# A change to a kernel

A Trainium2 kernel in raw Bass. Each change is traced through the code before it is run; then its result is given, and at the end why.

## The inputs

From the reference program:

~~~python
D_MODEL = 1024
BATCH = 1
SEQ = 512
DEPTH = 1
DEC_BATCH = 1
DEC_SEQ = 64
PAST_LEN = 256
CHUNK = 64
Q_BLOCK = 128
A_QK_DIM = 64
A_V_DIM = 2 * A_QK_DIM
A_HEADS = D_MODEL // 256
A_WIDTH = A_HEADS * A_V_DIM
B_DIM = 64
B_HEADS = D_MODEL // 128
B_WIDTH = B_HEADS * B_DIM
MIX_WIDTH = A_WIDTH + B_WIDTH
IN_SPLITS = [A_WIDTH, 2 * A_WIDTH, 3 * A_WIDTH, 3 * A_WIDTH + B_WIDTH, 3 * A_WIDTH + 2 * B_WIDTH]
IN_COLS = 3 * A_WIDTH + 3 * B_WIDTH
N_EXPERTS = 64
TOP_K = 6
N_GROUPS = 8
TOPK_GROUPS = 4
EXPERTS_PER_GROUP = N_EXPERTS // N_GROUPS
D_EXPERT = D_MODEL // 4
D_SHARED = D_MODEL // 4
ROUTED_SCALE = 2.5
EPS = 1e-6
NEG_INF = -1e30
kernel_name = "hymba_diffattn_stickbreak_moe_adaln_stream_step"
_drawn_inputs = setup_inputs
def setup_inputs(seed: int = 0) -> dict:
    key = jax.random.key(seed)
    ks = jax.random.split(key, 26)
    f32 = jnp.float32
    nrm = lambda k, shape, s: jax.random.normal(k, shape, f32) * s
    d = D_MODEL
    return {
        'x_prompt': nrm(ks[0], (BATCH, SEQ, d), 1.0),
        'x_sample': nrm(ks[1], (DEC_BATCH, DEC_SEQ, d), 1.0),
        'cache_a_k': nrm(ks[2], (DEPTH, DEC_BATCH, PAST_LEN, A_HEADS, 2 * A_QK_DIM), 1.0),
        'cache_a_v': nrm(ks[3], (DEPTH, DEC_BATCH, PAST_LEN, A_HEADS, A_V_DIM), 1.0),
        'cache_b_k': nrm(ks[4], (DEPTH, DEC_BATCH, PAST_LEN, B_HEADS, B_DIM), 1.0),
        'cache_b_v': nrm(ks[5], (DEPTH, DEC_BATCH, PAST_LEN, B_HEADS, B_DIM), 1.0),
        'c_prompt': nrm(ks[6], (BATCH, d), 1.0),
        'c_sample': nrm(ks[7], (DEC_BATCH, d), 1.0),
        'w_ada': nrm(ks[8], (DEPTH, d, 6 * d), 0.5 * d ** -0.5),
        'b_ada': nrm(ks[9], (DEPTH, 6 * d), 0.02),
        'w_in': nrm(ks[10], (DEPTH, d, IN_COLS), d ** -0.5),
        'lam_params': nrm(ks[11], (DEPTH, 4, A_QK_DIM), 0.1),
        'g_sub_a': 1.0 + nrm(ks[12], (DEPTH, A_V_DIM), 0.02),
        'g_sub_b': 1.0 + nrm(ks[13], (DEPTH, B_DIM), 0.02),
        'w_out': nrm(ks[14], (DEPTH, MIX_WIDTH, d), MIX_WIDTH ** -0.5),
        'w_router': nrm(ks[15], (DEPTH, d, N_EXPERTS), d ** -0.5),
        'b_router': nrm(ks[16], (DEPTH, N_EXPERTS), 0.01),
        'w_gate': nrm(ks[17], (DEPTH, N_EXPERTS, d, D_EXPERT), d ** -0.5),
        'w_up': nrm(ks[18], (DEPTH, N_EXPERTS, d, D_EXPERT), d ** -0.5),
        'w_down': nrm(ks[19], (DEPTH, N_EXPERTS, D_EXPERT, d), D_EXPERT ** -0.5),
        'w_shared_gate': nrm(ks[20], (DEPTH, d, D_SHARED), d ** -0.5),
        'w_shared_up': nrm(ks[21], (DEPTH, d, D_SHARED), d ** -0.5),
        'w_shared_down': nrm(ks[22], (DEPTH, D_SHARED, d), D_SHARED ** -0.5),
        'g_final': 1.0 + nrm(ks[23], (d,), 0.02),
    }
def setup_inputs(seed=0):
    import zlib
    import numpy as np
    out = dict(_drawn_inputs(seed))
    spreads = {}
    factors = {'cache_b_k': 3.176, 'g_sub_a': 4.39, 'g_sub_b': 3.524, 'g_final': 2.908}
    for name, (base, spread) in spreads.items():
        noise = np.random.default_rng([zlib.crc32(name.encode()), seed]).standard_normal(out[name].shape)
        drawn = base * np.exp(spread * noise) if base else spread * noise
        out[name] = __import__('jax').numpy.asarray(drawn.astype(out[name].dtype))
    for name, factor in factors.items():
        out[name] = (out[name] * factor).astype(out[name].dtype)
    return out
~~~

## The kernel

This version passes the check below. Parts that the changes do not touch are left out, as marked.

~~~python
from contextlib import ExitStack
import concourse.bass as bass
from concourse import mybir
F32 = mybir.dt.float32
I32 = mybir.dt.int32
U32 = mybir.dt.uint32
ALU = mybir.AluOpType
ACT = mybir.ActivationFunctionType
AX = mybir.AxisListType.X
P = 128
D = 1024
KC = D // P
TP, TS = 512, 64
T = TP + TS
TH = T // 2
NT = TP // P + 1
# ... lines 17 to 20 left out
DB = 64
NE, NG, EG = 64, 8, 8
# ... lines 23 to 29 left out
NI = NE + T * TOPK // SLOT
# ... lines 31 to 34 left out
def build(nc, x_prompt, x_sample, cache_a_k, cache_a_v, cache_b_k, cache_b_v, c_prompt, c_sample, w_ada, b_ada,
# ... lines 36 to 38 left out
    with ctx:
        sem = lambda name: ctx.enter_context(nc.semaphore(name))
        N_ARENA = 53000
        arena = ctx.enter_context(nc.sbuf_tensor("arena", [P, N_ARENA], F32))
        bank = [ctx.enter_context(nc.psum_tensor(f"bank{i}", [P, 512], F32)) for i in range(8)]
# ... lines 44 to 48 left out
        def at(base, *shape, dt=F32):
            n = 1
            for s in shape:
                n *= s
            v = arena[:, base:base + n]
            if dt != F32:
                v = v.bitcast(dt)
            if len(shape) == 2:
                v = v.rearrange("p (a b) -> p a b", b=shape[1])
            elif len(shape) == 3:
                v = v.rearrange("p (a b c) -> p a b c", b=shape[1], c=shape[2])
            return v
# ... lines 61 to 64 left out
        a_att = take(KC * T * 2 + KC * PAST + NT * D + PT * D)
        a_tmp = take(7168)
        X = at(a_x, NT, D)
        HT = at(a_h, KC, T)
        OA = at(a_h, NT, D)
        RING = [at(a_ring + 4096 * i, KC, 512) for i in range(3)]
        QT = at(a_att, KC, T)
        OT = QT
        a_kt = a_att + KC * T
        KT = at(a_kt, KC, T)
        a_ckt = a_kt + KC * T
        CKT = at(a_ckt, KC, PAST)
        a_v = a_ckt + KC * PAST
        V = at(a_v, NT, D)
        XN = V
        CV = at(a_v + NT * D, PT, D)
        BIAS = at(a_tmp, HA, 512)
        KO = [at(a_tmp + o, 512) for o in (2048, 2560, 3072, 5632, 6144, 6656)]
        CK = at(a_tmp + 3584, PT, D)
        a_keep = take(1536)
        SE = [at(a_tmp + 3584, 2, 512), at(a_tmp + 4608, 2, 512), at(a_keep, 2, 512)]
        JUNK = SE[2].rearrange("p a b -> p (a b)")
        WT = at(a_tmp + 5632, 2, 512)
        LK = at(a_tmp, 2, 1536)
        LS = at(a_tmp + 6144, 3, P)
        AT = at(a_tmp + 3072, 2, 1536)
        H2S = at(a_tmp, NT, D)
        SA = at(a_keep, 2, T)
# ... lines 93 to 95 left out
        DN = [at(a_att + 4096 + 2048 * i, 2, D) for i in (3, 0, 1, 2)] + [at(a_tmp + 5120, 2, D)]
# ... lines 97 to 101 left out
        HG = [at(a_tmp + 512 * i, 512) for i in range(2)]
        YO = [at(a_tmp + 1024 + 512 * i, 512) for i in range(2)]
        HGT = at(a_tmp + 2048, 4, 2, SLOT)
        HGS = at(a_tmp + 2560, 512)
        SI = at(a_tmp + 4224, P)
        AC = at(a_tmp + 4352, P)
        AE = at(a_tmp + 4480, 2, SLOT)
        G1 = at(a_tmp + 5120, 2, D)
        G2 = at(a_tmp + 5120, 2, D)
        GF = at(a_tmp + 3200, D)
        IDENT = at(take(P), P)
# ... lines 113 to 117 left out
        CT = at(take(KC * 32), KC, 32)
# ... lines 119 to 121 left out
        ADA_AT = [a_att + FIRST * i for i in range(5)] + [a_v + NT * D, a_tmp + FIRST, a_tmp + 2 * FIRST]
        ADA = [at(b, FIRST) for b in ADA_AT]
        MOD = at(take(96), 48, 2)
        WR = at(take(KC * NE), KC, NE)
# ... lines 126 to 146 left out
        def rt(*shape, dt=F32):
# ... lines 148 to 151 left out
            assert r0[0] <= a_tmp
            return at(r0[0] - n, *shape, dt=dt)
        SC = rt(NT, NE)
        SEL = rt(NT, NE)
        G8 = rt(NT * NG, 8)
        GS = rt(NT, 12)
        GTOP = rt(NT, 8)
        GREP = rt(NT, 8)
        GOUT = rt(NT, 12)
        KEEP = rt(NT, NG)
        NEGK = rt(NT, NG)
        SELX = rt(NT, NE + 2)
        ETOP = rt(NT, 8)
# ... lines 165 to 171 stand in the diff
        RDEN = rt(NT)
        NB_I = rt(NE, dt=I32)
        NB_J = rt(NE, dt=I32)
        NB = rt(NE)
        ZE = rt(NE)
        INC = rt(NE)
        STF = rt(NE + 2)
        SB = rt(NE)
        SL = rt(NT, NE)
        S8 = rt(NT, 8)
        SIDX = rt(NT, 8, dt=I32)
# ... lines 183 to 193 left out
        EJ = at(a_tmp + 4736, TOPK, NE)
        DIAG = at(a_tmp + 2048, 2, YP, P)
        YB = [[(0, at(a_ring, TOPK, D))],
              [(0, at(a_ring + 6144, TOPK, D))],
              [(0, at(a_att, TOPK, D))],
              [(0, at(a_att + 6144, 4, D)), (4, at(a_tmp, 2, D))],
# ... lines 200 to 204 left out
        h2_rows = nc.dram_tensor("h2_rows", (T, D), F32, kind="Internal").ap()
        y_rows = nc.dram_tensor("y_rows", (T * YK, D), F32, kind="Internal").ap()
# ... lines 207 to 215 left out
        sq_done, ms_ready, rs_ready, xn_ready = map(sem, ("sq_done", "ms_ready", "rs_ready", "xn_ready"))
        tr_done, tr_dve, tr_act = map(sem, ("tr_done", "tr_dve", "tr_act"))
# ... lines 218 to 228 left out
        lt_done, lt_evac, logit_done, sc_ready, h2t_done, h2_evac = map(sem, ("lt_done", "lt_evac", "logit_done", "sc_ready", "h2t_done", "h2_evac"))
# ... lines 230 to 278 left out
        def _(sp):
# ... lines 280 to 290 left out
            for g, parts in enumerate(groups):
                if g == G_IN + 3:
                    sp.wait_ge(ada_done, ADA_FIRST)
                    sp.dma_start(WR, kp(w_router[0])).then_inc(router_ld, 16)
# ... lines 295 to 316 left out
            sp.wait_ge(tr_done, 27)
# ... lines 318 to 359 left out
            for t in range(NT):
                sp.wait_ge(y_ready, t + 1)
                r = ROWS[t]
                dst = y_prompt[0, t * P:t * P + P, :] if t < 4 else y_sample[0]
                sp.dma_start(dst, X[0:r, t, :]).then_inc(y_stored, 16)
            sp.wait_ge(y_stored, 16 * NT)
        @block.gpsimd
        def _(pool):
# ... lines 368 to 372 left out
            pool.memset(IDENT, 0.0)
# ... lines 374 to 378 left out
            pool.affine_select(out=IDENT, in_=IDENT, compare_op=ALU.not_equal, fill=1.0, base=0, pattern=[[-1, P]], channel_multiplier=1)
# ... lines 380 to 384 left out
            for a, (kp_o, ks_o, vp_o, vs_o) in enumerate(((ak_p, ak_s, av_p, av_s), (bk_p, bk_s, bv_p, bv_s))):
# ... lines 386 to 389 left out
                c = slice(512 * a, 512 * a + 512)
                pool.dma_start(vp_o[0, 0].rearrange("(t p) h d -> p t (h d)", p=P), V[:, 0:4, c]).then_inc(new_stored, 16)
                pool.dma_start(vs_o[0, 0].rearrange("s h d -> s (h d)"), V[0:TS, 4, c]).then_inc(new_stored, 16)
                for t in range(NT):
                    u = NT * a + t
                    pool.wait_ge(kb_evac, u + 1)
                    dst = kp_o[0, 0, t * P:t * P + P] if t < 4 else ks_o[0, 0]
                    pool.dma_start(dst.rearrange("s h d -> s (h d)"), KO[u % 6][0:ROWS[t], :]).then_inc(ko_stored[u % 6], 16)
# ... lines 398 to 400 left out
            def later_logs(h):
                if h:
                    pool.wait_ge(p_done, 3 * h)
                else:
                    for b, c in enumerate((2, 2, 2, 2, 1, 1)):
# ... lines 406 to 409 left out
                pool.tensor_tensor(LS[:, 0, :], lk[:, ZO[2] + P:ZO[2] + 2 * P], lk[:, ZO[3]:ZO[3] + P], ALU.add).then_inc(ls_ready, 1)
                pool.wait_ge(lk_ready, 3 * h + 2)
                pool.wait_ge(ls_ready, 2 * h + 1)
                pool.tensor_tensor(LS[:, 1, :], lk[:, ZO[1] + P:ZO[1] + 2 * P], lk[:, ZO[2]:ZO[2] + P], ALU.add)
                pool.tensor_tensor(LS[:, 2, :], lk[:, ZO[1] + 2 * P:ZO[1] + 3 * P], LS[:, 0, :], ALU.add).then_inc(ls_ready, 1)
# ... lines 415 to 438 left out
            pool.wait_ge(tr_done, 27)
            pool.wait_ge(logit_done, 1)
# ... lines 441 to 457 left out
            def gather(i, x, column):
# ... lines 459 to 461 left out
                pool.indirect_dma_start(HG[x], None, h2_halves, bass.IndirectOffsetOnAxis(ap=ICUR[:, x:x + 1], axis=0),
                                        bounds_check=2 * T - 1, oob_is_err=False).then_inc(gathered[x], 16)
            def scatter(i, x):
# ... lines 465 to 467 left out
                pool.indirect_dma_start(y_halves, bass.IndirectOffsetOnAxis(ap=ICUR[:, 2 + x:3 + x], axis=0), YO[x], None,
                                        bounds_check=2 * T * YK - 1, oob_is_err=False).then_inc(scattered[x], 16)
# ... lines 470 to 472 left out
            for x in range(2):
                pool.indirect_dma_start(y_halves, bass.IndirectOffsetOnAxis(ap=IDX[:, 1, 0:1], axis=0), YO[x], None,
                                        bounds_check=2 * T * YK - 1, oob_is_err=False).then_inc(scattered[x], 16)
# ... lines 476 to 493 left out
                pool.tensor_tensor(RS[:, t:t + 1], SS[:, t:t + 1], HALF[:, 0, 0:1], ALU.pow).then_inc(fin_rs, 1)
            pool.wait_ge(new_stored, 64)
            for b, c in enumerate((2, 2, 2, 2, 1, 1)):
                pool.wait_ge(ko_stored[b], 16 * c)
        @block.tensor
        def _(pe):
            def back(src, r, b):
                for k in range(KC):
                    last = pe.transpose(bank[b + k // 4][0:r, (k % 4) * P:(k % 4 + 1) * P], src(k), IDENT)
                return last
            def turn_chunk(src, k):
# ... lines 505 to 517 stand in the diff
                    last = pe.transpose(bank[4][:, k * TS:k * TS + TS], src[0:TS, 4, k * P:k * P + P], IDENT[0:TS, 0:TS])
                last.then_inc(tr_done, 1)
# ... lines 520 to 525 stand in the diff
                for k in range(KC):
                    q = k % 4
                    last = pe.matmul(bank[6][32 * q:32 * q + 32, :], CT[:, k, :], RING[g % 3][:, k, :], start=(k < 4), stop=(k >= 4),
                                     tile_position=(0, 32 * q))
                last.then_inc(ada_done, 1)
            def ada_first(k):
                pe.wait_ge(ada_ld[k], 16)
                for q in range(ADA_FIRST):
                    last = pe.matmul(bank[6][32 * q:32 * q + 32, :], CT[:, k, :], ADA[k][:, 512 * q:512 * q + 512], start=(k == 0), stop=(k == KC - 1),
                                     tile_position=(0, 32 * q))
                if k == KC - 1:
                    last.then_inc(ada_done, ADA_FIRST)
            def ada_turn_first():
                pe.wait_ge(mr_ready, ADA_FIRST)
                for m in range(4):
                    last = pe.matmul(bank[6][:, 0:32].rearrange("p (q m s) -> p q m s", m=4, s=2)[:, :, m, :], MR[:, m * P:m * P + P],
                                     IDENT.rearrange("p (q s) -> p q s", s=32)[:, :, 0:2], start=True, stop=True)
# ... lines 543 to 548 left out
            def wide(w, src, m, a, b, chunk=None):
                for k in range(KC):
# ... lines 551 to 553 left out
                    pe.matmul(bank[a][:, 0:TH], lw, src[:, k, 0:TH], start=(k == 0), stop=(k == KC - 1))
                    last = pe.matmul(bank[b][:, 0:TH], lw, src[:, k, TH:T], start=(k == 0), stop=(k == KC - 1))
# ... lines 556 to 558 left out
            pe.transpose(bank[7][:, 0:66], SMALL[0:66, :], IDENT[0:66, 0:66]).then_inc(small_t, 1)
# ... lines 560 to 562 left out
            pe.wait_ge(xn_ready, NT)
            for k in range(4):
                turn_chunk(XN, k)
            ada_first(4)
            ada_first(5)
            turn(XN, 0, begun=4)
# ... lines 569 to 574 left out
            turned(0)
            def keys_back(a, t):
# ... lines 577 to 585 left out
                for m in range(4):
                    last = pe.transpose(b[0:r, m * P:m * P + P], KT[:, 4 * a + m, t * P:t * P + r], IDENT)
# ... lines 588 to 590 left out
            for n in range(6):
# ... lines 592 to 596 left out
                for t in range(NT if n % 3 == 2 else 4):
                    if n % 3 < 2:
# ... lines 599 to 604 left out
                        wide(w, HT, t, 2 * (t % 2), 2 * (t % 2) + 1, ready if n == t == 0 else None).then_inc(proj_done, 2 if t == 3 else 1)
                    else:
                        pe.wait_ge(before, base + (3 if t < 2 else 5))
                        r = ROWS[t]
                        for k in range(KC):
                            if t < 4:
                                last = pe.matmul(bank[t][:, :], HT[:, k, t * P:t * P + P], w[:, k, :], start=(k == 0), stop=(k == KC - 1))
                            else:
                                for x in range(2):
                                    last = pe.matmul(bank[4][x * TS:x * TS + TS, 0:256], HT[:, k, TP:T], w[:, k, 256 * x:256 * x + 256],
# ... lines 615 to 621 left out
            for j in range(PT):
                for a in range(2):
# ... lines 624 to 626 left out
                    for m in range(4):
                        last = pe.transpose(b[:, m * P:m * P + P], CK[:, j, 512 * a + m * P:512 * a + m * P + P], IDENT)
                    last.then_inc(kb_done, 1)
            def a_scores(u):
# ... lines 631 to 639 left out
                for m in range(2):
# ... lines 641 to 644 left out
                    else:
                        pe.matmul(b[0:r, 0:PAST], q, CKT[m * DB:m * DB + DB, h, :], start=True, stop=True)
                        last = pe.matmul(b[0:r, PAST:PAST + TS], q, KT[m * DB:m * DB + DB, h, TP:T], start=True, stop=True)
                last.then_inc(sa_done, 1)
            def a_turn(u):
# ... lines 650 to 656 left out
                for j in range((KEYS[i] + P - 1) // P):
                    w = min(P, KEYS[i] - j * P)
                    last = pe.transpose(bank[4 + u % 2][0:w, j * P:j * P + r], SE[u % 3][0:r, 1, j * P:j * P + w], IDENT[0:r, 0:r])
# ... lines 660 to 680 left out
            def b_scores(h):
# ... lines 682 to 685 left out
                for j in ((2, 3, 1, 0) if h < HB else (2, 1, 0)):
                    if h < HB:
                        o = h % 2 * DB
                        last = pe.matmul(zbank(h, j), KT[o:o + DB, 4 + h // 2, j * P:j * P + P], QT[o:o + DB, 4 + h // 2, j * P:TP],
                                         start=(j < 3), stop=True, skip_group_check=True)
                        if j != 2:
                            last.then_inc(z_done, 1)
                    else:
                        r = P if j < PT else TS
                        for x, g in enumerate((0, 2, 4, 6, 1, 3, 5, 7)):
# ... lines 696 to 699 left out
                            k = CKT[o:o + DB, 4 + g // 2, j * P:j * P + P] if j < PT else KT[o:o + DB, 4 + g // 2, TP:T]
                            last = pe.matmul(bank[3 * (h % 2) + j][0:r, g * TS:g * TS + TS], k, QT[o:o + DB, 4 + g // 2, TP:T],
                                             start=(g == 0), stop=True, skip_group_check=True)
                        last.then_inc(z_done, 1)
            def b_sums(h):
                for j in ((3, 2, 1, 0) if h < HB else (2, 1, 0)):
                    s = min(j, 2)
                    pe.wait_ge(lk_ready, 3 * h + 3 - s)
                    if h < HB:
                        out = zbank(h, j)
                        last = pe.matmul(out, NTRI, LK[:, h % 2, ZO[j]:ZO[j] + ZW[j]], start=False, stop=True, skip_group_check=True)
                        if j < 3:
                            last = pe.matmul(out[:, P:2 * P], NONES, LK[:, h % 2, ZO[j + 1]:ZO[j + 1] + P], start=False, stop=True, skip_group_check=True)
                        if j < 2:
                            pe.wait_ge(ls_ready, 2 * h + 2 - j)
                            later = LS[:, 0, :] if j == 1 else LS[:, 1:3, :].rearrange("p a b -> p (a b)")
                            last = pe.matmul(out[:, 2 * P:ZW[j]], NONES, later, start=False, stop=True, skip_group_check=True)
                        if j != 3:
                            last.then_inc(p_done, 1)
                    else:
                        r = P if j < PT else TS
                        out = bank[3 * (h % 2) + j][0:r, :]
                        last = pe.matmul(out, NTRI[0:r, 0:r], LK[0:r, h % 2, j * 512:j * 512 + 512], start=False, stop=True, skip_group_check=True)
                        for l in range(j + 1, 3):
                            rl = P if l < PT else TS
                            last = pe.matmul(out, NONES[0:rl, 0:r], LK[0:rl, h % 2, l * 512:l * 512 + 512], start=False, stop=True, skip_group_check=True)
                        last.then_inc(p_done, 1)
            def b_values(h):
# ... lines 728 to 736 left out
                else:
                    pe.wait_ge(eb_done, 3 * HB + 3)
                    for g in range(HB):
                        c = slice(512 + g * DB, 512 + g * DB + DB)
# ... lines 741 to 757 left out
            def on_rows(first, s, a, b):
                for k in range(KC):
                    last = pe.matmul(bank[(a, b)[k // 4]][:, (k % 4) * P:(k % 4 + 1) * P], MOD[:, first + k, s:s + 1].to_broadcast([P, P]), IDENT, start=True, stop=True)
# ... lines 761 to 763 left out
            turn(OA, 1, half=(on_ready, NT + HB), sample=(on_ready, NT + HB + 1))
            pe.wait_ge(mod_ready, 12)
            on_rows(16, 0, 5, 6).then_inc(g1_mm, 1)
            turned(1)
# ... lines 768 to 772 left out
                if t == 2:
                    pe.wait_ge(g1_ready, 1)
                if t == 3:
                    pe.wait_ge(x1_ready, 1)
                for n in range(2):
                    for k in range(KC):
                        last = pe.matmul(bank[WOB[t][n]][:, :], OT[:, k, t * P:t * P + P], w[n][:, k, :], start=(k == 0), stop=(k == KC - 1))
                last.then_inc(wo_done, 1)
            pe.wait_ge(g1_ready, 2)
            for k in range(KC):
                for n in range(2):
# ... lines 784 to 806 stand in the diff
            shared_in(0)
            pe.wait_ge(mask_ready, 1)
            pe.wait_ge(h2_evac, NT)
            pe.matmul(bank[6][:, 0:NT * NE], UP, M.rearrange("p t e -> p (t e)"), start=True, stop=False)
            pe.matmul(bank[6][:, 0:NT * NE], ONES, MS[:, 0:NT, :].rearrange("p t e -> p (t e)"), start=False, stop=True)
            pe.matmul(bank[7][:, 0:NE], ONES, MS[:, NT, :], start=True, stop=True).then_inc(pos_done, 1)
            shared_in(1)
            for u in range(NT * TOPK):
                t, k = divmod(u, TOPK)
                if t in (0, 2):
                    pe.wait_ge(ohi_ready, t // 2 * TOPK + k + 1)
# ... lines 818 to 820 left out
                for half in range(2):
                    last = pe.matmul(bank[7][half * SLOT:half * SLOT + SLOT, 0:IC], OHP[t % 2][:, k, :], OHI[t % 2][:, k, :], start=(u == 0), stop=(u == NT * TOPK - 1))
                last.then_inc(oh_done, 1)
            pe.wait_ge(sc_ready, 1)
# ... lines 825 to 827 left out
            def turn_in():
                for c in range(4):
                    last = pe.transpose(bank[1][:, c * P:c * P + P], HGS[:, c * P:c * P + P], IDENT)
# ... lines 831 to 843 left out
            def turn_out():
                pe.transpose(bank[2][:, 0:P], AC, IDENT).then_inc(at_done, 1)
# ... lines 846 to 909 left out
        def _(act):
# ... lines 911 to 919 left out
            def turned(r, dst, scale, shift, ks=range(1, KC, 2)):
                for k in ks:
                    act.wait_ge(tr_done, 9 * r + k + 1)
                    if scale:
                        ins = act.activation(dst[:, k, 0:TP], bank[k % 4][:, :], ACT.Identity, scale=scale(k), bias=shift(k) if shift else 0.0)
                    else:
                        ins = act.copy(dst[:, k, 0:TP], bank[k % 4][:, :])
                    ins.then_inc(tr_act, 1)
            act.wait_ge(smt_ready, 1)
            act.activation(CT[:, :, 0:2], SMT[:, 0:16].rearrange("p (s k) -> p k s", k=KC), ACT.Silu).then_inc(c_ready, 1)
# ... lines 930 to 935 left out
            turned(0, HT, None, None)
            act.wait_ge(mod_ready, ADA_FIRST)
            act.wait_ge(tr_dve, 5)
            act.wait_ge(tr_act, 4)
            for k in range(1, KC, 2):
                for s, c in ((0, slice(0, TP)), (1, slice(TP, T))):
                    ins = act.activation(HT[:, k, c], HT[:, k, c], ACT.Identity, scale=MOD[:, 8 + k, s:s + 1], bias=MOD[:, k, s:s + 1])
                ins.then_inc(ht_act, 1)
            def keys_out(q):
                act.wait_ge(kb_done, q + 1)
                b = bank[5 + 2 * (q % 2)]
                if q < 2 * NT:
# ... lines 948 to 950 left out
                    act.copy(KO[q % 6][0:r, :], b[0:r, :]).then_inc(kb_evac, 1)
                else:
                    j, a = divmod(q - 2 * NT, 2)
                    act.copy(CKT[:, 4 * a:4 * a + 4, j * P:j * P + P], b.rearrange("p (m c) -> p m c", c=P)).then_inc(kb_evac, 1)
            for n_g in (0, 2, 4):
                for t in range(NT if n_g == 2 else 4):
                    act.wait_ge(proj_done, 5 * n_g + t + (2 if n_g != 2 and t == 3 else 1))
                    if n_g == 2:
                        if t < 4:
                            ins = act.copy(V[:, t, 0:512], bank[t][:, :])
                        else:
                            for x in range(2):
                                ins = act.copy(V[0:TS, 4, 256 * x:256 * x + 256], bank[4][x * TS:x * TS + TS, 0:256])
                    else:
                        dst, scale = (QT[:, 0:4], -DB ** -0.5) if n_g == 0 else (KT[:, 4:8], 1.0)
                        for x in range(2):
                            ins = act.activation(dst[:, t, x * TH:x * TH + TH], bank[2 * (t % 2) + x][:, 0:TH], ACT.Copy, scale=scale)
# ... lines 968 to 974 left out
            def a_exp(u):
                i, h = UNITS[u]
                r = ROWS[i]
                for m in range(2):
                    act.wait_ge(sa_read, 2 * u + m + 1)
                    s = SE[u % 3][0:r, m, 0:KEYS[i]]
                    act.activation(s, s, ACT.Exp, scale=-1.0, bias=MINS[0:r, u % 3, m:m + 1], accum_out=SUMS[0:r, i, h, m:m + 1]).then_inc(ea_done, 1)
            def a_turned(u):
# ... lines 983 to 990 left out
                if i < 4:
                    act.copy(WT[:, u % 2, 0:KEYS[i]], b[:, 0:KEYS[i]]).then_inc(wta_evac, 1)
                else:
                    for j in range(3):
                        w = P if j < PT else TS
                        ins = act.copy(WT[0:w, u % 2, j * P:j * P + TS], b[0:w, j * P:j * P + TS])
                    ins.then_inc(wta_evac, 1)
            def a_out(u):
# ... lines 999 to 1004 left out
                act.copy(OA[0:r, i, h * P:h * P + P], bank[6 + u % 2][0:r, 0:P]).then_inc(oa_evac, 1)
# ... lines 1006 to 1016 left out
            def b_fade(h):
                for x, s in enumerate((2, 1, 0)):
# ... lines 1019 to 1021 left out
                    act.activation(v, v, ACT.Exp, scale=-1.0).then_inc(fade_ready, 1)
            def b_log(h):
                for x, s in enumerate((2, 1, 0)):
# ... lines 1025 to 1027 left out
                    act.activation(v, v, ACT.Ln, bias=1.0).then_inc(lk_ln, 1)
            def b_exp(h):
                for x, s in enumerate((2, 1, 0)):
# ... lines 1031 to 1035 left out
            def b_out(h):
                act.wait_ge(pvb_done, h + 1)
                if h < HB:
                    act.copy(OA[:, 0:4, 512 + h * DB:512 + h * DB + DB], bank[7][:, 0:4 * DB].rearrange("p (t d) -> p t d", d=DB)).then_inc(ob_evac, 1)
                else:
                    act.copy(OA[0:TS, 4, 512:D], bank[7][0:TS, :]).then_inc(ob_evac, 1)
# ... lines 1042 to 1044 left out
                if 1 <= h <= HB + 1:
                    b_exp(h - 1)
                if h <= HB:
                    b_log(h)
                if h >= 2:
                    b_out(h - 2)
            turned(1, OT, lambda k: GA[:, k // 4:k // 4 + 1], None)
            for s in range(2):
                act.wait_ge(g1_mm, s + 1)
                for x in range(2):
                    ins = act.copy(G1[:, s, 512 * x:512 * x + 512], bank[((5, 6), (7, 4))[s][x]][:, :])
# ... lines 1056 to 1072 stand in the diff
                act.wait_ge(h2t_done, t + 1)
                rows = H2S[0:r, t, :].rearrange("p (k q) -> p k q", q=P)
                act.copy(rows[:, :, 0:64], bank[b][0:r, :].rearrange("p (q k) -> p k q", k=KC))
                act.copy(rows[:, :, 64:P], bank[b + 1][0:r, :].rearrange("p (q k) -> p k q", k=KC)).then_inc(h2_evac, 1)
                act.wait_ge(h2_evac, t + 1)
                act.dma_start(h2_rows[t * P:t * P + r, :], H2S[0:r, t, :]).then_inc(h2_stored, 16)
            for m in range(2):
                act.wait_ge(sg_done, m + 1)
                for x in range(2):
                    ins = act.activation(SA[:, m, x * TH:x * TH + TH], bank[SGB[m][x]][:, 0:TH], ACT.Silu)
                ins.then_inc(sg_silu, 1)
            act.wait_ge(h2_stored, 16 * NT)
            act.activation(AC, IDENT, ACT.Copy, scale=0.0).then_inc(ac_ready, 1)
            act.wait_ge(start_ready, 1)
            pairs = act.value_load(START[0:1, NE + 1:NE + 2], min_val=1, max_val=NI // 2)
            def stage(i, x, count):
                act.wait_ge(gathered[x], count)
                act.copy(HGS, HG[x]).then_inc(hg_staged, 1)
# ... lines 1091 to 1093 left out
            with act.Fori(0, pairs) as g:
                act.activation(CT[:, 0, 2:3], CT[:, 0, 3:4], ACT.Silu)
                for x in range(2):
                    i = g * 2 + x
                    act.wait_ge(at_done, i + 1)
                    act.copy(AE.rearrange("p f s -> p (f s)"), bank[2][:, 0:P]).then_inc(ae_ready, 1)
# ... lines 1100 to 1104 left out
            act.copy(AE.rearrange("p f s -> p (f s)"), bank[2][:, 0:P]).then_inc(ae_ready, 1)
            for s in range(2):
                act.wait_ge(g2_mm, s + 1)
                for n in range(2):
                    ins = act.copy(G2[:, s, 512 * n:512 * n + 512], bank[(4, 6)[s] + n][:, :])
# ... lines 1110 to 1115 left out
            def diagonals(t):
                if t >= 2:
                    act.wait_ge(sd_done, t - 1)
                for k in range(YP):
                    ins = act.activation(DIAG[:, t % 2, k, :], IDENT, ACT.Copy, scale=W6[:, t, k:k + 1])
                ins.then_inc(diag_ready, 1)
            def first_term(t):
                acc = y_row(t, YP)
                act.wait_ge(yb_ld[t], 16 * len(YB[t]))
                act.activation(acc, acc, ACT.Copy, scale=W6[0:ROWS[t], t, YP:YP + 1]).then_inc(yb_first, 1)
# ... lines 1126 to 1136 left out
        def _(dve):
# ... lines 1138 to 1147 left out
            def mod(a):
                dve.wait_ge(mod_mm, a + 1)
                dve.scalar_tensor_tensor(out=MOD[:, 4 * a:4 * a + 4, :], in0=bank[6][:, 0:8].rearrange("p (m s) -> p m s", s=2),
                                         scalar=1.0 if a in (2, 3, 8, 9) else 0.0,
                                         in1=SMT[:, 16 + 4 * a:20 + 4 * a].unsqueeze(2).to_broadcast([P, 4, 2]), op0=ALU.add, op1=ALU.add).then_inc(mod_ready, 1)
            def mod_first():
                dve.wait_ge(mod_mm, ADA_FIRST)
                for x in range(2):
                    ins = dve.scalar_tensor_tensor(out=MOD[:, 8 * x:8 * x + 8, :], in0=bank[6][:, 16 * x:16 * x + 16].rearrange("p (c s) -> p c s", s=2),
                                                   scalar=float(x), in1=SMT[:, 16 + 8 * x:24 + 8 * x].unsqueeze(2).to_broadcast([P, 8, 2]),
                                                   op0=ALU.add, op1=ALU.add)
                ins.then_inc(mod_ready, ADA_FIRST)
            def means(t0, t1):
                dve.tensor_scalar(SS[:, t0:t1], SS[:, t0:t1], 1.0 / D, EPS, ALU.mult, ALU.add).then_inc(ms_ready, 1)
            def norm(t):
                r = ROWS[t]
                dve.tensor_scalar(XN[0:r, t, :], X[0:r, t, :], RS[0:r, t:t + 1], None, ALU.mult).then_inc(xn_ready, 1)
            def turned(r, dst, scale, shift, ks=range(0, KC, 2)):
                for k in ks:
                    dve.wait_ge(tr_done, 9 * r + k + 1)
                    if shift:
                        dve.tensor_scalar(dst[:, k, 0:TP], bank[k % 4][:, :], scale(k, 0), shift(k, 0), ALU.mult, ALU.add).then_inc(tr_dve, 1)
                    elif scale:
# ... lines 1171 to 1177 stand in the diff
                    dve.tensor_copy(dst[:, :, TP:T], bank[4][:, :].rearrange("p (k s) -> p k s", s=TS)).then_inc(tr_dve, 1)
                    return
                for k in range(KC):
                    b = bank[4][:, k * TS:k * TS + TS]
                    if shift:
                        ins = dve.tensor_scalar(dst[:, k, TP:T], b, scale(k, 1), shift(k, 1), ALU.mult, ALU.add)
                    else:
                        ins = dve.tensor_scalar(dst[:, k, TP:T], b, scale(k, 1), None, ALU.mult)
                ins.then_inc(tr_dve, 1)
            dve.memset(CT, 0.0)
            dve.memset(SUMS, 1.0)
# ... lines 1189 to 1195 left out
            chain(dve.tensor_tensor(lm, lp[:, :, 0, :], lp[:, :, 1, :], ALU.mult))
            dve.tensor_reduce(LAM[0:1, :], lm, AX, ALU.add).then_inc(lam_sum, 1)
            dve.wait_ge(smt_ready, 1)
            dve.tensor_scalar(GA[:, 0:1], SMT[:, 64:65], 1.0 - LAM0, None, ALU.mult)
            dve.tensor_copy(GA[:, 1:2], SMT[:, 65:66])
            dve.wait_ge(pool_c, 1)
            chain(dve.tensor_reduce(SEL2, IDENT.rearrange("p (q s) -> p s q", s=32)[:, 0:2, :], AX, ALU.add))
            chain(dve.scalar_tensor_tensor(out=BIAS[:, 0, :], in0=BIAS[:, 0, :], scalar=-1.0, in1=BIAS[:, 0, :], op0=ALU.mult, op1=ALU.max))
            for h in (1, 2, 3):
                ins = dve.tensor_scalar(BIAS[:, h, :], BIAS[:, 0, :], 2.0 ** (-8.0 * (h + 1) / HA), None, ALU.mult)
            chain(ins)
            chain(dve.tensor_scalar(BIAS[:, 0, :], BIAS[:, 0, :], 2.0 ** (-8.0 / HA), None, ALU.mult))
# ... lines 1208 to 1216 left out
            turned(0, HT, None, None)
# ... lines 1218 to 1223 left out
            dve.wait_ge(tr_act, 4)
            dve.wait_ge(tr_dve, 5)
            for k in range(0, KC, 2):
                for s, c in ((0, slice(0, TP)), (1, slice(TP, T))):
                    ins = dve.tensor_scalar(HT[:, k, c], HT[:, k, c], MOD[:, 8 + k, s:s + 1], MOD[:, k, s:s + 1], ALU.mult, ALU.add)
                ins.then_inc(ht_dve, 1)
            for n_g in (1, 3, 5):
                for t in range(NT if n_g == 5 else 4):
# ... lines 1232 to 1238 left out
                    else:
                        dst, scale = (QT[:, 4:8], DB ** -0.5) if n_g == 3 else (KT[:, 0:4], 1.0)
                        for x in range(2):
                            ins = dve.tensor_scalar(dst[:, t, x * TH:x * TH + TH], bank[2 * (t % 2) + x][:, 0:TH], scale, None, ALU.mult)
                    ins.then_inc(proj_dve, 2 if n_g != 5 and t == 3 else 1)
            def a_read(u):
# ... lines 1245 to 1249 left out
                for m in range(2):
                    dve.tensor_tensor_reduce(SE[u % 3][0:r, m, 0:k], BIAS[0:r, h, BOFF[i]:BOFF[i] + k], bank[2 * (u % 2) + m][0:r, 0:k], 1.0, 3e38,
                                             ALU.add, ALU.min, MINS[0:r, u % 3, m:m + 1]).then_inc(sa_read, 1)
            def a_weights(u):
# ... lines 1254 to 1258 left out
                chain(dve.tensor_scalar(co, co, SUMS[0:r, i, h, 0:1], NLAM[0:r, :], ALU.mult, ALU.mult))
                dve.scalar_tensor_tensor(out=SE[u % 3][0:r, 1, 0:k], in0=SE[u % 3][0:r, 1, 0:k], scalar=co, in1=SE[u % 3][0:r, 0, 0:k],
                                         op0=ALU.mult, op1=ALU.add).then_inc(wa_ready, 1)
# ... lines 1262 to 1270 left out
            def b_abs(h):
                for x, s in enumerate((2, 1, 0)):
# ... lines 1273 to 1278 left out
            def b_keep(h):
                for x, s in enumerate((2, 1, 0)):
# ... lines 1281 to 1283 left out
                    ins = dve.scalar_tensor_tensor(out=v, in0=b[0:r, 0:w], scalar=0.0, in1=v, op0=ALU.max, op1=ALU.add)
                    if h < HB:
                        chain(ins)
                        for c in [ZO[j] for j in ([0], [1], [2, 3])[s]]:
                            d = LK[:, h % 2, c:c + P]
                            ins = dve.tensor_tensor(d, d, UP, ALU.mult)
                    elif s == 2:
                        chain(ins)
                        d = v.rearrange("p (h q) -> p h q", q=TS)
                        ins = dve.tensor_tensor(d, d, UP[0:TS, 0:TS].unsqueeze(1).to_broadcast([TS, HB, TS]), ALU.mult)
                    ins.then_inc(lk_ready, 1)
            def a_mean():
                dve.wait_ge(oa_evac, len(UNITS))
                s0 = SUMS[:, :, :, 0]
                chain(dve.scalar_tensor_tensor(out=s0, in0=s0, scalar=EPS * P, in1=s0, op0=ALU.mult, op1=ALU.mult))
                chain(dve.tensor_tensor(OS[:, :, 0:HA], OS[:, :, 0:HA], s0, ALU.add))
                dve.tensor_scalar(OS[:, :, 0:HA], OS[:, :, 0:HA], 1.0 / P, None, ALU.mult).then_inc(osa_ready, 1)
            def a_norm(t):
# ... lines 1302 to 1304 left out
                dve.tensor_tensor(a, a, OR[0:r, t, 0:HA].unsqueeze(2).to_broadcast([r, HA, P]), ALU.mult).then_inc(on_ready, 1)
            def b_heads(h):
                return OA[:, 0:4, 512 + h * DB:512 + h * DB + DB] if h < HB else OA[0:TS, 4, 512:D].rearrange("p (h d) -> p h d", d=DB)
            def b_mean(h):
# ... lines 1309 to 1311 left out
                chain(dve.tensor_tensor(sq, o, o, ALU.mult))
                chain(dve.tensor_reduce(m, sq, AX, ALU.add))
                dve.tensor_scalar(m, m, 1.0 / DB, EPS, ALU.mult, ALU.add).then_inc(osb_ready, 1)
            def b_norm(h):
                dve.wait_ge(orb_ready, h + 1)
                o = b_heads(h)
                dve.tensor_tensor(o, o, b_stat(OR, h).unsqueeze(2).to_broadcast([P, 4, DB] if h < HB else [TS, HB, DB]), ALU.mult).then_inc(on_ready, 1)
            for b, c in enumerate((2, 2, 2, 2, 1, 1)):
# ... lines 1320 to 1342 left out
            turned(1, OT, lambda k, s: GA[:, k // 4:k // 4 + 1], None)
            dve.wait_ge(new_stored, 64)
            scale2, shift2 = lambda k, s: MOD[:, 32 + k, s:s + 1], lambda k, s: MOD[:, 24 + k, s:s + 1]
            for t in range(NT):
                if t == 4:
                    turned(2, HT, scale2, shift2, (0, 2))
                r = ROWS[t]
                dve.wait_ge(wo_done, t + 1)
                dve.wait_ge(g1_ready, t // 4 + 1)
                for x in range(2):
                    c = slice(512 * x, 512 * x + 512)
                    b = bank[WOB[t][x]] if t < 4 else bank[7][x * TS:x * TS + TS, :]
                    ins = dve.tensor_tensor(XN[0:r, t, c], b[0:r, :], G1[0:r, t // 4, c], ALU.mult)
# ... lines 1356 to 1367 stand in the diff
            dve.memset(MS[:, 0, :], 0.0)
            dve.memset(EREP, -3e38)
            dve.memset(SC, 0.5).then_inc(sc_clear, 1)
            dve.wait_ge(sc_ready, 1)
            chain(dve.tensor_tensor(SEL, SC, BR.unsqueeze(1).to_broadcast([P, NT, NE]), ALU.add))
            for t in range(NT):
                for g in range(NG):
                    last = dve.max(G8[:, t * NG + g, :], SEL[:, t, g * EG:g * EG + EG])
            chain(last)
            g8 = G8.rearrange("p (t g) e -> p t g e", g=NG)
            chain(dve.tensor_tensor(GS[:, :, 0:NG], g8[:, :, :, 0], g8[:, :, :, 1], ALU.add))
# ... lines 1379 to 1386 left out
            chain(dve.tensor_scalar(NEGK, KEEP, 1.0, BIG, ALU.subtract, ALU.mult))
            for t in range(NT):
                v = SELX[:, t, 0:NE].rearrange("p (g e) -> p g e", e=EG)
                last = dve.tensor_tensor(v, SEL[:, t, :].rearrange("p (g e) -> p g e", e=EG), KEEP[:, t, :].unsqueeze(2).to_broadcast([P, NG, EG]), ALU.mult)
            chain(last)
            for t in range(NT):
                v = SELX[:, t, 0:NE].rearrange("p (g e) -> p g e", e=EG)
                last = dve.tensor_tensor(v, v, NEGK[:, t, :].unsqueeze(2).to_broadcast([P, NG, EG]), ALU.add)
# ... lines 1395 to 1404 left out
            for t in range(NT):
                ins = dve.tensor_tensor(MS[:, t + 1, :], MS[:, t, :], M[:, t, :], ALU.add)
# ... lines 1407 to 1410 left out
            chain(dve.tensor_scalar(NB_I, bank[7][:, 0:NE], float(SLOT - 1), None, ALU.add))
# ... lines 1412 to 1414 left out
            chain(dve.tensor_tensor_scan(INC, NB, ZE, 0.0, ALU.add, ALU.add))
            chain(dve.tensor_tensor(STF[:, 0:NE], INC, NB, ALU.subtract))
            chain(dve.tensor_scalar(NB_I[:, 0:1], INC[:, NE - 1:NE], 1.0, None, ALU.add))
# ... lines 1418 to 1420 left out
            chain(dve.tensor_scalar(SB, STF[:, 0:NE], float(SLOT), float(SLOT + 1), ALU.mult, ALU.add))
            chain(dve.tensor_tensor(SL, bank[6][:, 0:NT * NE].rearrange("p (t e) -> p t e", e=NE), SB.unsqueeze(1).to_broadcast([P, NT, NE]), ALU.add))
            chain(dve.tensor_tensor(SL, SL, M, ALU.mult))
# ... lines 1424 to 1433 left out
            for t in range(NT):
# ... lines 1435 to 1441 left out
                dve.tensor_tensor(OHP[t % 2], OHP[t % 2], RECF[:, t, 0:TOPK].unsqueeze(2).to_broadcast(each), ALU.mult).then_inc(ohp_ready, 1)
# ... lines 1443 to 1446 left out
            dve.tensor_scalar(IDX[0:SLOT, 1, :], bank[7][0:SLOT, 0:IC], float(NONE), None, ALU.add)
            chain(dve.tensor_scalar(IDX[SLOT:P, 1, :], bank[7][SLOT:P, 0:IC], float(NONE + 1), None, ALU.add))
# ... lines 1449 to 1453 left out
            for f in range(2):
                dve.wait_ge(sg_silu, f + 1)
                dve.wait_ge(sg_done, 3 + f)
                for x in range(2):
                    a = SA[:, f, x * TH:x * TH + TH]
                    ins = dve.tensor_tensor(a, a, bank[SGB[2 + f][x]][:, 0:TH], ALU.mult)
# ... lines 1460 to 1465 left out
            with dve.Fori(0, pairs) as g:
                for x in range(2):
# ... lines 1468 to 1472 left out
                    dve.tensor_tensor(AC, SI, bank[0][:, P:2 * P], ALU.mult).then_inc(ac_ready, 1)
                    out_rows(i, x, (g + 1) * 16)
            out_rows(pairs * 2, 0, (pairs + 1) * 16)
            chain(dve.tensor_tensor(COMB, SC, M, ALU.mult))
            chain(dve.tensor_reduce(DEN, COMB, AX, ALU.add))
            chain(dve.tensor_scalar(DEN, DEN, 1e-38, None, ALU.max))
            chain(dve.reciprocal(RDEN, DEN))
            chain(dve.tensor_scalar(RDEN, RDEN, 2.5, None, ALU.mult))
            chain(dve.tensor_tensor(COMB, COMB, RDEN.unsqueeze(2).to_broadcast([P, NT, NE]), ALU.mult))
            for t in range(NT):
                for k in range(TOPK):
                    ins = dve.scalar_tensor_tensor(out=EJ[:, k, :], in0=SL[:, t, :], scalar=S8[:, t, k:k + 1], in1=COMB[:, t, :],
                                                   op0=ALU.is_equal, op1=ALU.mult, accum_out=W6[:, t, k:k + 1])
                chain(ins)
            dve.sem_inc(w6_ready)
            def finish(t):
                r = ROWS[t]
                dve.wait_ge(fin_sq, t + 1)
                dve.tensor_scalar(SS[:, t:t + 1], SS[:, t:t + 1], 1.0 / D, EPS, ALU.mult, ALU.add).then_inc(fin_ms, 1)
                dve.wait_ge(fin_rs, t + 1)
                dve.scalar_tensor_tensor(out=X[0:r, t, :], in0=X[0:r, t, :], scalar=RS[0:r, t:t + 1], in1=GF[0:r, :], op0=ALU.mult, op1=ALU.mult).then_inc(y_ready, 1)
            def routed(t):
# ... lines 1495 to 1498 left out
                for k in range(YP + 1, TOPK):
                    chain(dve.scalar_tensor_tensor(out=acc, in0=y_row(t, k), scalar=W6[0:r, t, k:k + 1], in1=acc, op0=ALU.mult, op1=ALU.add))
                dve.wait_ge(sd_done, t + 1)
                for n in range(2):
                    a = acc[:, 512 * n:512 * n + 512]
                    ins = dve.tensor_tensor(a, a, sd_out(t, n), ALU.add)
# ... lines 1505 to 1507 left out
                chain(dve.tensor_tensor(acc, acc, G2[0:r, t // 4, :], ALU.mult))
                dve.tensor_tensor(X[0:r, t, :], X[0:r, t, :], acc, ALU.add).then_inc(fin_x, 1)
# ... lines 1510 to 1536 left out
~~~

## The check

Each version is built for the chip and then run in the instruction-level simulator with its race detector on. The run must end, and the outputs must be finite and agree with the reference within bounds. A version can fail by a data race, a semaphore race, a deadlock, NaN or inf, wrong values, a read of memory that it has not written, or a refusal by the build. The simulator fills memory that was never written with NaN and refuses most reads of bytes that still belong to an earlier tile. The race detector takes semaphore waits and drains, with what follows from them, as order. Queue order serves between TensorE's matmuls and transposes, except in the row-tile case below; on another engine it does not order a compute instruction's write after an earlier compute instruction's read, whatever the distance. It also counts as data races, when nothing orders them, two engines on one PSUM bank and 32-partition quadrant, reads included; two matmuls from different row tiles of one tiling mode into one bank and quadrant; and two Pool instructions in which different Q7 cores both read or both write the same 16 partitions, the cores being counted from each operand's start partition. A wait on an engine's compute instruction covers its earlier compute instructions. Most reads of SBUF or PSUM bytes last written under another tensor's name are refused, padding included.

## Change 1, to the kernel above

~~~diff
--- before.py
+++ after.py
@@ -165,7 +165,7 @@
         EREP = rt(NT, 8)
         EOUT = rt(NT, NE + 2)
         M = rt(NT, NE)
-        LT = at(a_tmp + 6144, 256 + TS)
+        LT = at(a_tmp + 6144, 256)
         MS = at(a_tmp + 5120, NT + 1, NE)
         COMB = rt(NT, NE)
         DEN = rt(NT)
@@ -505,13 +505,16 @@
                 for t in range(4):
                     last = pe.transpose(bank[k % 4][:, t * P:t * P + P], src[:, t, k * P:k * P + P], IDENT)
                 last.then_inc(tr_done, 1)
-            def turn(src, r, half=None, sample=None, begun=0):
+            def turn(src, r, half=None, sample=None, begun=0, only_prompt=False):
                 for k in range(begun, KC):
                     if k == 4 and half:
                         pe.wait_ge(*half)
                     if k >= 4:
                         pe.wait_ge(tr_act if k % 2 else tr_dve, (4 if k % 2 else 5) * r + (k - 4) // 2 + 1)
                     turn_chunk(src, k)
+                if not only_prompt:
+                    turn_sample(src, sample)
+            def turn_sample(src, sample=None):
                 if sample:
                     pe.wait_ge(*sample)
                 for k in range(KC):
@@ -520,6 +523,9 @@
             def turned(r):
                 pe.wait_ge(tr_dve, 5 * (r + 1))
                 pe.wait_ge(tr_act, 4 * (r + 1))
+            def turned_sample():
+                pe.wait_ge(tr_dve, 15)
+                pe.wait_ge(tr_act, 13)
             def ada(a, g):
                 pe.wait_ge(ring_ld[g % 3], ring_count(g))
                 pe.wait_ge(mod_ready, a)
@@ -784,23 +790,30 @@
                     last = pe.matmul(bank[7][n * TS:n * TS + TS, :], OT[:, k, TP:T], w[n][:, k, :], start=(k == 0), stop=(k == KC - 1))
             last.then_inc(wo_done, 1)
             pe.wait_ge(xn_ready, NT + 4)
-            turn(XN, 2, sample=(xn_ready, 2 * NT))
-            turned(2)
+            turn(XN, 2, only_prompt=True)
             pe.wait_ge(router_ld, 32)
-            for k in range(KC):
-                for c, dst, src in ((0, slice(0, 256), slice(0, 256)), (NE, slice(0, 256), slice(256, TP)), (0, slice(256, 256 + TS), slice(TP, T))):
-                    last = pe.matmul(bank[5][c:c + NE, dst], WR[:, k, :], HT[:, k, src], start=(k == 0 and dst.start == 0), stop=(k == KC - 1), skip_group_check=True)
+            for x, k in enumerate((0, 1, 2, 3, 5, 7, 4, 6)):
+                pe.wait_ge(tr_act if k % 2 else tr_dve, (8 if k % 2 else 10) + k // 2 + 1)
+                for c in range(2):
+                    last = pe.matmul(bank[5][c * NE:c * NE + NE, 0:256], WR[:, k, :], HT[:, k, 256 * c:256 * c + 256], start=(x == 0), stop=(x == KC - 1))
             last.then_inc(lt_done, 1)
+            turn_sample(XN, (xn_ready, 2 * NT))
             pe.wait_ge(lt_evac, 1)
             for j in range(2):
-                pe.transpose(bank[4][:, j * P:j * P + P], LT[:, j * P:j * P + P], IDENT)
-            last = pe.transpose(bank[4][0:TS, 2 * P:2 * P + NE], LT[0:NE, 256:256 + TS], IDENT[0:NE, 0:NE])
+                last = pe.transpose(bank[5][:, j * P:j * P + P], LT[:, j * P:j * P + P], IDENT)
             last.then_inc(logit_done, 1)
-            for t in range(NT):
+            def rows_back(t):
                 if t >= 2:
                     pe.wait_ge(h2_evac, t - 1)
                 r = ROWS[t]
                 back(lambda k: HT[:, k, t * P:t * P + r], r, 6 if t % 2 == 0 else 0).then_inc(h2t_done, 1)
+            rows_back(0)
+            turned_sample()
+            for k in range(KC):
+                last = pe.matmul(bank[4][0:TS, 0:NE], HT[:, k, TP:T], WR[:, k, :], start=(k == 0), stop=(k == KC - 1))
+            last.then_inc(logit_done, 1)
+            for t in range(1, NT):
+                rows_back(t)
             def shared_in(m):
                 wide(WSG, HT, m, *SGB[m]).then_inc(sg_done, 1)
             pe.wait_ge(sh_ld, 32)
@@ -1056,17 +1069,21 @@
                 ins.then_inc(g1_ready, 1)
             for t in range(NT):
                 if t == 4:
-                    turned(2, HT, lambda k: MOD[:, 32 + k, 0:1], lambda k: MOD[:, 24 + k, 0:1], (1, 3))
+                    turned(2, HT, lambda k: MOD[:, 32 + k, 0:1], lambda k: MOD[:, 24 + k, 0:1])
                 act.wait_ge(x1_ready, t + 1)
                 squares(t, at(a_tmp + 2048, D), sq_done, NT + t)
-            turned(2, HT, lambda k: MOD[:, 32 + k, 0:1], lambda k: MOD[:, 24 + k, 0:1], (5, 7))
             act.wait_ge(lt_done, 1)
-            act.copy(LT[0:NE, :], bank[5][0:NE, 0:256 + TS])
-            act.copy(LT[NE:P, 0:256], bank[5][NE:P, 0:256]).then_inc(lt_evac, 1)
+            act.copy(LT, bank[5][:, 0:256]).then_inc(lt_evac, 1)
+            act.activation(CT[:, 0, 2:3], CT[:, 0, 3:4], ACT.Sigmoid)
+            act.wait_ge(tr_done, 27)
+            for k in range(1, KC, 2):
+                ins = act.activation(HT[:, k, TP:T], bank[4][:, k * TS:k * TS + TS], ACT.Identity, scale=MOD[:, 32 + k, 1:2], bias=MOD[:, 24 + k, 1:2])
+            ins.then_inc(tr_act, 1)
             act.wait_ge(logit_done, 1)
             act.wait_ge(sc_clear, 1)
-            act.activation(SC[:, 0:4, :].rearrange("p (h j) e -> p j h e", j=2), bank[4][:, 0:4 * NE].rearrange("p (j h e) -> p j h e", h=2, e=NE), ACT.Sigmoid)
-            act.activation(SC[0:TS, 4, :], bank[4][0:TS, 4 * NE:NT * NE], ACT.Sigmoid).then_inc(sc_ready, 1)
+            act.activation(SC[:, 0:4, :].rearrange("p (h j) e -> p j h e", j=2), bank[5][:, 0:4 * NE].rearrange("p (j h e) -> p j h e", h=2, e=NE), ACT.Sigmoid)
+            act.wait_ge(logit_done, 2)
+            act.activation(SC[0:TS, 4, :], bank[4][0:TS, 0:NE], ACT.Sigmoid).then_inc(sc_ready, 1)
             for t in range(NT):
                 r = ROWS[t]
                 b = 6 if t % 2 == 0 else 0
@@ -1171,7 +1188,7 @@
                         dve.tensor_scalar(dst[:, k, 0:TP], bank[k % 4][:, :], scale(k, 0), None, ALU.mult).then_inc(tr_dve, 1)
                     else:
                         dve.tensor_copy(dst[:, k, 0:TP], bank[k % 4][:, :]).then_inc(tr_dve, 1)
-                if KC - 2 not in ks:
+                if r == 2:
                     return
                 dve.wait_ge(tr_done, 9 * r + 9)
                 if not scale:
@@ -1356,12 +1373,16 @@
                 ins.then_inc(x1_part, 1)
                 dve.wait_ge(x1_part, t + 1)
                 dve.tensor_tensor(X[0:r, t, :], X[0:r, t, :], XN[0:r, t, :], ALU.add).then_inc(x1_ready, 1)
+                if t == 4:
+                    turned(2, HT, scale2, shift2, (4, 6))
                 dve.wait_ge(sq_done, NT + t + 1)
                 means(t, t + 1)
                 dve.wait_ge(rs_ready, 2 + t)
                 norm(t)
-            turned(2, HT, scale2, shift2, (4, 6))
-            dve.wait_ge(logit_done, 1)
+            dve.wait_ge(tr_done, 27)
+            for k in range(0, KC, 2):
+                ins = dve.tensor_scalar(HT[:, k, TP:T], bank[4][:, k * TS:k * TS + TS], scale2(k, 1), shift2(k, 1), ALU.mult, ALU.add)
+            ins.then_inc(tr_dve, 1)
             dve.memset(GS, -3e38)
             dve.memset(GREP, -3e38)
             dve.memset(SELX, -3e38)
~~~

### Trace

1. Hunks, in order.
 - LT shrinks from 320 to 256 columns at `a_tmp + 6144`.
 - `turn` gains `only_prompt`; the eight sample transposes into bank 4 move to `turn_sample`.
 - `turned_sample` waits for tr_dve 15 and tr_act 13.
 - PE tail: prompt turn, router matmuls for the prompt only into bank 5, `turn_sample`, LT transposes into bank 5, `rows_back(0)`, sample logits into bank 4, then the other rows. `logit_done` now reaches 2.
 - ACT: `turned` at t == 4 covers k = 1, 3, 5, 7; one LT copy; a Sigmoid on CT; the odd sample chunks out of bank 4; SC from banks 5 and 4.
 - DVE `turned` returns early when r == 2.
 - DVE: k = 4, 6 move into t == 4; the even sample chunks come out of bank 4; the `logit_done` wait goes.

2. Do the tr counts still meet? Rounds 0 and 1 leave tr_done 18, tr_dve 10, tr_act 8. Round 2's chunks bring tr_done to 26. DVE (0, 2) gives tr_dve 11, 12, and (4, 6) gives 13, 14. ACT gives tr_act 9 to 12. `turn` at k = 4 waits tr_dve 11, k = 5 tr_act 9, k = 6 tr_dve 12, k = 7 tr_act 10. The router loop waits `(8 if k % 2 else 10) + k // 2 + 1`: k = 0 is 11, k = 5 is 11, k = 7 is 12, k = 4 is 13, k = 6 is 14. The sample adds tr_done 27, tr_dve 15, tr_act 13, which `turned_sample` names. Every count is reached.

3. Is there a cycle? PE's prompt turn needs xn_ready 9, from norm(0) to norm(3). ACT at t == 4 waits tr_done 20, 22, 24, 26 before `squares(4)`; PE gives these with tr_dve 12 and tr_act 10 alone. DVE at t == 4 takes k = 0, 2, then wo_done 5 (issued before the turn), raises x1_ready 5, then takes k = 4, 6 (tr_done 23, 25), and only then waits sq_done 10. ACT reaches squares(4) after tr_done 26. norm(4) gives xn_ready 10, and `turn_sample` follows. ACT waits lt_done 1, which needs tr_dve 14 and tr_act 12, both raised earlier. The chain runs forward with no cycle.

4. Bank 5 as router output: c = 0 takes partitions 0 to 63, c = 1 takes 64 to 127, both with full K. The Trainium skill's PSUM page states that a starting matmul clears the bank only in the quadrants it writes, so `start=(x == 0)` for c = 1 leaves c = 0's bits alone. These are column tiles of one row tile. The first x is k = 0 and the last is k = 6, so start and stop match the loop order. The G1 copies that read bank 5 precede PE's `pe.wait_ge(g1_ready, 2)`.

5. LT: one ACT copy of bank 5, all 128 partitions and 256 columns, fills it wholly. It lies over G1[:, 1, 0:256], which DVE reads at t == 4. DVE's k = 4 and 6 evacuations come after that read and raise tr_dve to 14; PE waits for 14 and raises lt_done; ACT waits for lt_done. That order holds. PE then waits lt_evac before `bank[5][:, j * P:j * P + P]` is written, so ACT's bank 5 read is over.

6. SC: transpose j puts token rows in partitions, with h in 64-column halves; `"p (j h e) -> p j h e"` against `(h j)` maps token tile 2h + j, consistent with c = h and columns 128j. ACT waits logit_done 1 before bank 5 and logit_done 2 before bank 4. The mapping is right.

7. The DVE memsets lost `dve.wait_ge(logit_done, 1)`. What held those bytes? The rt buffers end at or below a_tmp and may cover XN; its start line is left out. `dve.wait_ge(tr_done, 27)` comes after the last XN transpose, so PE's reads are finished. MS at 5120 to 5503 does not meet LT at 6144. G1's row 0 was read before the x1_part waits. Nothing printed conflicts.

8. Bank 4 after `turn_sample`. The last transpose raises tr_done to 27. ACT runs `act.wait_ge(tr_done, 27)` and then, for k = 1, 3, 5, 7, reads `bank[4][:, k * TS:k * TS + TS]`. DVE runs `dve.wait_ge(tr_done, 27)` and then, for k = 0, 2, 4, 6, reads `bank[4][:, k * TS:k * TS + TS]`. First trips: ACT reads columns 64 to 127, DVE 0 to 63. Middle trips: ACT 192 to 255, DVE 128 to 191. Last trips: ACT 448 to 511, DVE 384 to 447. The columns differ, but all 512 fp32 columns are one 2 KiB bank, and each read covers all four quadrants.

9. Does anything order those two sets of reads? ACT's waits before its loop are lt_done 1 and tr_done 27; inside it there are none; it ends with tr_act 13. DVE's waits are rs_ready for norm(4) and tr_done 27; it ends with tr_dve 15. Neither engine waits on the other's increment: tr_act 13 and tr_dve 15 are awaited only by PE in `turned_sample`. ACT's table-warming Sigmoid on CT only delays ACT, which is timing and not order. In the earlier version all eight sample chunks were read by DVE alone, so this pairing is new. The PSUM page says ScalarE reading with VectorE reading one bank and quadrant raises the collision even on disjoint columns, with wrong data. The check counts reads against reads too. The question is answered: nothing orders them.

10. Remaining places. The sample logits write bank 4 after tr_dve 15 and tr_act 13, so after both readers. `rows_back(0)` writes banks 6 and 7, whose DVE read for t = 4 precedes tr_dve 13. HT's sample columns are read by PE only after `turned_sample`. The pool waits of tr_done 27 and logit_done 1 are met; its following lines 441 to 457 are left out. CT column 2 is written by ACT from column 3, both cleared by DVE at the start.

11. Weighing: counts, shapes and values hold, and there is no deadlock. The one fault is ACT and DVE both reading bank 4 on all four quadrants after the same semaphore value, with no edge between them. It is unordered on every schedule, so the race detector is expected to report a PSUM bank conflict there.

Verdict before the run: it fails with a data race (chance of passing: 4 in 100).

### Result

The version failed with a data race.

~~~text
PsumBankConflict: PSUM bank conflict (core 0): Activation READ(bank4) and the earlier DVE READ(bank4) both use PSUM bank 4, partitions 0-31, and nothing orders them: the earlier instruction is DVE instruction #395 and engine Activation is only synchronized with DVE instructions through #391.
Prior Instruction I-5224 : DVE TensorScalarPtr out=[dt.float32@arena_set+9088:[[53000, 128], [1, 64]]] in=[dt.float32@bank4_set+384:[[512, 128], [1, 64]], dt.float32@arena_set+51217:[[53000, 128], [1, 1]], dt.float32@arena_set+51201:[[53000, 128], [1, 1]]] op0=AluOpType.mult reverse0=False op1=AluOpType.add reverse1=False apply_transpose=False is_tensor_scalar_addr=False is_scalar_tensor_tensor=False is_tensor_tensor_scan=False negate_second_output=False  update:S[tr_dve]++1
Current Instruction I-4379 : ACT Activation wait:S[tr_done]>=27 out=[dt.float32@arena_set+6208:[[53000, 128], [1, 64]]] in=[dt.float32@bank4_set+64:[[512, 128], [1, 64]], dt.float32@arena_set+51191:[[53000, 128], [1, 1]], dt.float32@arena_set+51207:[[53000, 128], [1, 1]], 0] func=ActivationFunctionType.Identity 
~~~

## Trying a fix

Steps 8 and 9 found it: the prior DVE read starts at bank 4 column 384 (k = 6), the ACT read at column 64 (k = 1), and ACT knows DVE only through #391, not #395. ACT has to wait for tr_dve 15, the increment on that k = 6 read.

~~~diff
--- before.py
+++ after.py
@@ -1077,4 +1077,5 @@
             act.activation(CT[:, 0, 2:3], CT[:, 0, 3:4], ACT.Sigmoid)
             act.wait_ge(tr_done, 27)
+            act.wait_ge(tr_dve, 15)
             for k in range(1, KC, 2):
                 ins = act.activation(HT[:, k, TP:T], bank[4][:, k * TS:k * TS + TS], ACT.Identity, scale=MOD[:, 32 + k, 1:2], bias=MOD[:, 24 + k, 1:2])
~~~

The wait puts all four DVE reads of bank 4 before the first ACT read, and both engines still evacuate their halves. No cycle arises: DVE reaches 15 through sq_done 10, xn_ready 10 and tr_done 27, and ACT has already run squares(4). PE waits for both counts before the sample logits. No increment or space changes. What remains is a hidden conflict in left-out lines, such as the Pool's work after logit_done 1; that weighs lightly. Chance of passing: 87 in 100.

The patched version passed the check.

The patched version passed. The patch cures the fault, since ACT's reads of bank 4 now start after DVE's last one; it was not run on a chip. The split of the sample chunks between the engines stays, but their two loops can no longer overlap. Sending ACT's chunks to another free bank could keep that overlap, with the next writer of that bank checked. The forecast's worry about the Pool's left-out lines did not come true.

## Why change 1 failed

The rule comes from the check: two engines on one PSUM bank and 32-partition quadrant need an order, reads included. Before the change these lines were protected because DVE alone read all the sample chunks of this round out of bank 4, and one engine makes no such pair with itself.

A chip is at risk too: the Trainium skill's PSUM page reports that overlapping ScalarE and VectorE reads of one bank and quadrant, at disjoint columns as well, raised `PSUM_COLLISION` and mostly returned wrong data. Overlap was possible in the failing version, since both loops wait for the same count, but ACT first has the LT copy and the Sigmoid on CT to finish; it was not run on a chip.

The trace in hindsight. The verdict before the run was right. Steps 8 and 9 decided it, and both hold. The recount of step 2 holds as well: 18 + 8 + 1 = 27 for tr_done, 10 + 4 + 1 = 15 for tr_dve, 8 + 4 + 1 = 13 for tr_act. Step 7 rested partly on left-out lines for where the rt buffers lie, and step 10 left lines 441 to 457 open. The pass of the patched version, which keeps those lines, settles both doubts for the check. No second fault showed.

To carry over. When evacuation of one PSUM bank is split between ScalarE and VectorE, look for an order between the two engines' reads, directly or through a third engine, or for separate banks or separate 32-partition quadrants; disjoint columns do not separate them. When a chunk moves to another bank, also check who writes that bank next.
